# A change to a kernel

A Trainium2 kernel in raw Bass. Each change is traced through the code before it is run; then its result is given, and at the end why.

## The inputs

From the reference program:

~~~python
D_MODEL = 1024
BATCH = 1
SEQ = 256
DEPTH = 1
N_MIXERS = 4
EPS = 1e-6
CONV_WIDTH = 31
HGRN_EXPAND = 128
HGRN_HEADS = D_MODEL // HGRN_EXPAND
HGRN_CHUNK = 64
POOL_WINDOWS = (2, 4, 8, 16)
POOL_GROUPS = len(POOL_WINDOWS)
POOL_DIM = D_MODEL // POOL_GROUPS
SB_HEADS = 16
SB_HEAD_DIM = D_MODEL // SB_HEADS
SB_BLOCK = 128
MOE_GROUPS = 4
MOE_EXPERTS_PER_GROUP = 8
MOE_EXPERTS = MOE_GROUPS * MOE_EXPERTS_PER_GROUP
MOE_TOP_K = 2
MOE_HIDDEN = D_MODEL // 2
MOE_BLOCK = 128
DEPTH_2 = 2
N_A = DEPTH_2 // 2
N_B = DEPTH_2 - N_A
H_A = 16
NOPE_A = 64
ROPE_A = 32
V_A = 64
Q_LORA = 768
KV_LORA = 256
WIDTH_A = H_A * V_A
QBLOCK = 128
H_B = 16
HD_B = 64
WIDTH_B = H_B * HD_B
MOBA_BLOCK = 256
MOBA_TOPK = 3
QCHUNK = 8
THETA = 10000.0
LN_EPS = 1e-5
RMS_EPS = 1e-6
ALPHA = (2 * DEPTH_2) ** 0.25
BETA = (8 * DEPTH_2) ** (-0.25)
_drawn_inputs = setup_inputs
def setup_inputs(seed=0):
    out = dict(first_inputs(seed))
    for name, value in second_inputs(seed + 1).items():
        if name != "x":
            out[name + "_2"] = value
    return out
def setup_inputs(seed=0):
    import zlib
    import numpy as np
    out = dict(_drawn_inputs(seed))
    spreads = {}
    factors = {'ada_b': 3.007,
     'norm_mix_g': 5.403,
     'conv_b_in': 8.0,
     'conv_b_dw': 7.356,
     'conv_ln_g': 4.909,
     'conv_ln_b': 6.692,
     'moe_b_rg': 8.0,
     'moe_b_re': 8.0,
     'mla_q_norm_2': 8.0,
     'mla_kv_norm_2': 8.0}
    for name, (base, spread) in spreads.items():
        noise = np.random.default_rng([zlib.crc32(name.encode()), seed]).standard_normal(out[name].shape)
        drawn = base * np.exp(spread * noise) if base else spread * noise
        out[name] = __import__('jax').numpy.asarray(drawn.astype(out[name].dtype))
    for name, factor in factors.items():
        out[name] = (out[name] * factor).astype(out[name].dtype)
    return out
~~~

## The kernel

This version passes the check below. Parts that the changes do not touch are left out, as marked.

~~~python
from contextlib import ExitStack
import numpy as np
import concourse.bass as bass
from concourse import mybir
ALU = mybir.AluOpType
ACT = mybir.ActivationFunctionType
F32 = mybir.dt.float32
I32 = mybir.dt.int32
AX = mybir.AxisListType
P = 128
T = 256
NT = T // P
D = 1024
KD = D // P
TAPS = 31
EXPERTS = 32
GROUPS = 4
PER_GROUP = EXPERTS // GROUPS
CHOICES = GROUPS + EXPERTS
HIDDEN = 512
KF = HIDDEN // P
SLOTS_A = 2 * T
WIN = 64
PADDED = SLOTS_A + WIN
NOWHERE = SLOTS_A
BIG = 1e30
EPS = 1e-6
LN_EPS = 1e-5
ALPHA = 4 ** 0.25
HEADS = 16
NOPE, ROPE = 64, 32
QK = NOPE + ROPE
HD = 64
KQ = 768 // P
KKV = 256 // P
SCALE_A = QK ** -0.5
SCALE_B = HD ** -0.5
# ... lines 38 to 43 stand in the diff
LOOPS = EXPERTS // BODY - 1
PEELED = EXPERTS - LOOPS * BODY
FIRST = 3
PE_TAPS = (3, 3, 3, 3, 3, 3, 3, 5)
POOL_TAPS = (9, 9, 9, 9, 9, 9, 9, 8)
PRODUCTS = 3
SUMS = 3
LAST = KD - 1
PE_ORDER = (0, 1, 2, 3, 4, LAST, 5, 6)
DIAGS = 8
SPLIT = 704
PAIRS = HEADS // 2
COMBINED = (0, 1, 4, 5, 2, 3, 6, 7)
LATE = (29, 30, 31)
Y_SUMMED = 3
EARLY = 2
VALUE_PARTS = (3, 3, 3, 3, 2, 2, 0)
FILLED = 7
OUT_PARTS = {6: ((0, 0, 2),), 7: ((1, 0, 2),), 8: ((0, 2, 4), (1, 2, 4)), 9: ((0, 4, 6), (1, 4, 6))}
OUT_DONE = 6
C_IDENT, C_ONES = 0, P
TOK_GROUPS = ((0, 4), (4, 7), (7, 8))
R_STRICT, R_IOTA = 0, P
R_IOTA32 = R_IOTA
R_IOTA2 = P + SLOTS_A
R_COLS = 2 * P + SLOTS_A
A_MASK, A_COS, A_SIN = 0, T, 2 * T
A_COLS = 3 * T
B_COLS = 2 * T
# ... lines 73 to 81 left out
def two_blocks(nc, A, out):
    with ExitStack() as ctx:
# ... lines 84 to 86 left out
        def sem(name):
            if name not in sems:
                sems[name] = ctx.enter_context(nc.semaphore(name))
            return sems[name]
        R0 = RING * SLOT
        R = R0 + KD * T
        arena = sb("arena", [P, R + 13312])
        consts = sb("consts", [P, 2 * P])
        par = sb("par", [P, PAR])
        mod = sb("mod", [P, 48])
        der = sb("der", [P, 40])
        table = sb("table", [1, 4 * EXPERTS + 4], I32)
        ps = [ctx.enter_context(nc.psum_tensor(f"bank{i}", [P, 512], F32)) for i in range(8)]
        def area(off, k, n):
            return arena[:, off:off + k * n].rearrange("p (k n) -> p k n", k=k)
        ident = consts[:, C_IDENT:C_IDENT + P]
        ones = consts[:, C_ONES:C_ONES + P]
        def col(name, j=0):
            return par[:, COL[name] + j:COL[name] + j + 1]
        a1, a2 = der[:, 8:16], der[:, 16:24]
        own = der[:, 28:28 + 2 * NT * BODY].rearrange("p (b q) -> p b q", b=BODY)
        eps6, eps5 = der[:, 24:25], der[:, 25:26]
        xT = area(R0, KD, T)
        sq = area(R + 2048, KD, T)
        h = area(R + 4096, KD, T)
        u = area(R + 6144, KD, TAPS - 1 + T)
        y = area(R + 8432, KD, T)
        sg = area(R + 10480, 4, T)
        diag = area(R, DIAGS, P)
        cact = area(R + 12288, KD, 32)
        ada_rows = arena[:, R + 1024:R + 1536]
        pool_sum = area(R + 12544, SUMS, T)
        product = area(R + 11504, PRODUCTS, T)
        y_sum = sq[:, KD - 1, :]
# ... lines 121 to 133 stand in the diff
        squares, square_sums, std_tok, rstd_tok = (token_stats[:, 0:6].rearrange("p (t g) -> p t g", t=NT), token_stats[:, 8:10],
                                                   token_stats[:, 10:12], token_stats[:, 12:14])
        waste = area(R + 2048, NT, D)
        iota_down = arena[:, R + 1792:R + 1792 + EXPERTS]
        xg = area(R, KD, PADDED)
        xw = [area(R + 4608 + b * KD * WIN, KD, WIN) for b in range(BODY)]
        first_xw = arena[:, R + 4608:R + 4608 + 2 * KD * WIN].rearrange("p (e k n) -> p e k n", e=2, k=KD)
        hid = arena[0:WIN, R + 5632:R + 5632 + HIDDEN]
        extra = R + 6144
        weighted = [area(R + 10880 + b * NT * P, NT, P) for b in range(BODY)]
        y_e = arena[:, R + 11392:R + 11904]
# ... lines 145 to 151 stand in the diff
        gate = area(R + 2048, KD, T)
        v = area(R + 4096, NT, D)
        o = area(R + 6144, KD, T)
        sq2 = o
        x_raw = area(R + 8192, KD, T)
        eps_var = arena[:, R + 10240:R + 10240 + T]
        raw = area(R + 6144, 4, 2 * T)
        prob = area(R + 8192, 4, 3 * P)
        prob_t = area(R + 9728, 4, 3 * P)
        ac = arena[:, R + 11264:R + 11264 + A_COLS]
        std2 = arena[:, R + 12032:R + 12288]
        smin = area(R + 12288, 4, 2)
        ssum = area(R + 12296, 4, 2)
        srec = area(R + 12304, 4, 2)
        wrope = area(R + 12352, KD, ROPE)
        fold = arena[:, R + 12608:R + 12608 + ROPE]
        last_stats = arena[:, R + 12640:R + 12664]
        shift = arena[:, R + 12664:R + 12664 + NT]
        qb = area(QUERIES * SLOT, KD, T)
        kb = area(QUERIES * SLOT + 2048, KD, T)
        raw_b = area(KEYS * SLOT, KD, T)
        turned = area(KEYS * SLOT + 2048, KD, T)
        x_rows = area(R, NT, D)
        affine = area(KEYS * SLOT, 4, D)
        stats = area(R + 12312, NT, 20)
        def start_of(s):
            return extra if s == EXTRA else s * SLOT
        def slot(s, k=KD, n=512):
            return area(start_of(s), k, n)
# ... lines 181 to 200 left out
        for j in range(KD):
            plan(("proj1", j), j % 2)
        for g, banks in enumerate(((2, 3), (4, 7), (0, 0))):
# ... lines 204 to 260 left out
            if layer:
                plan("last", 2)
            for t in range(NT):
                for half in range(2):
                    if layer == 0:
                        plan(("back", t, half), 4 + 2 * t + half, readers=4)
        def may_fill(pe, name):
            b, _, before, _ = use[name]
            if before:
                pe.wait_ge(sem(f"bank{b}_read"), before)
            return ps[b]
        def filled(eng, name):
            b, n, _, _ = use[name]
            eng.wait_ge(sem(f"bank{b}_full"), n + 1)
            return ps[b]
        def full(name):
            return sem(f"bank{use[name][0]}_full")
        def read(name):
            return sem(f"bank{use[name][0]}_read")
        def moved(eng, name):
            b, _, _, after = use[name]
            eng.wait_ge(sem(f"bank{b}_read"), after)
        def partly_moved(eng, name, n):
            b, _, before, _ = use[name]
            eng.wait_ge(sem(f"bank{b}_read"), before + n)
        def adds_before(m):
            j = next(c for c in range(KD) if m < sum(POOL_TAPS[:c + 1]))
            return m - j if m > sum(POOL_TAPS[:j]) else m - j + 1
        def adds_through(j):
            return sum(POOL_TAPS[:j + 1]) - (j + 1)
        def rows_of(i):
            return arena[:, R + 4608:R + 5120] if i == 10 else ada_rows
        def whole(s, n=SLOT):
            return arena[:, s * SLOT:s * SLOT + n]
        chunks = []
        def chunk(name, s, parts, last):
# ... lines 297 to 304 stand in the diff
                chunk((kind, n), s, [(whole(s), A["w_glu"][n])], ("glu_g", 2 * n + 1))
            else:
                chunk((kind, n), s, [(whole(s), A["w_conv_out"][n])], ("proj1", 4 * n + 3))
        CHUNKS_A = len(chunks)
        loads = []
        for e in range(EXPERTS):
            loads += [("gate", e), ("up", e)] + ([("down", e - 1)] if e else [])
        loads.append(("down", EXPERTS - 1))
        MATRIX = {"gate": 0, "up": 1, "down": 2}
# ... lines 314 to 320 stand in the diff
                follows[name] = loads[n - RING - int(n > JOIN)]
                home[name] = home[follows[name]]
        back = [name for name in loads[-RING - 1:] if home[name] != EXTRA]
        assert [home[name] for name in back[RING_C:]] == [QUERIES, KEYS]
        def next_c():
            return home[back[(len(chunks) - CHUNKS_A) % RING_C]]
        for n in range(2):
            s = next_c()
            chunk(("cq", n), s, [(whole(s), A["w_cq"][n])], ("cq", 4 * n + 3))
        for n in range(2):
            s = next_c()
            chunk(("gate", 0, n), s, [(whole(s), A["w_gate_a"][n])], ("gate", 0, 4 * n + 3))
        s = next_c()
        chunk("ukv", s, [(whole(s), A["w_ukv"][0])], ("v1", 1, 1))
        for n in range(4):
            s = next_c()
            chunk(("uq", n), s, [(whole(s, KQ * 384), A["w_uq"][n])], ("qr", n))
        for n in range(2):
            s = next_c()
            chunk(("wo", 0, n), s, [(whole(s), A["w_out_a"][n])], ("out", 0, 1, n))
        for kind, w in (("kv", A["w_kv"]), ("in", A["w_in_b"])):
            for n in range(4):
                s = next_c()
                if n < 2:
                    last = ("raw", int(kind == "in"), 4 * n + 3)
                else:
                    last = ("v2", 1, n - 2) if kind == "kv" else ("gate", 1, 4 * n - 5)
                chunk((kind, n), s, [(whole(s), w[n])], last)
        for n in range(2):
            s = next_c()
            chunk(("wo", 1, n), s, [(whole(s), A["w_out_b"][n])], ("out", 1, 1, n))
        landed, place, count = {}, {}, [0] * (RING + 1)
        first_half, halves_landed = {}, [0] * (RING + 1)
        def in_halves(name):
            kind, e = follows.get(name, ("down", 0))
            return (kind != "down" and e < FIRST) or (name[0] != "down" and name[1] in LATE)
        for i, (name, s, parts, _) in enumerate(chunks):
            if i == CHUNKS_A:
                for of in loads:
                    count[home[of]] += 16
                    landed[of] = count[home[of]]
                    if in_halves(of):
                        halves_landed[home[of]] += 16
                        first_half[of] = halves_landed[home[of]]
            count[s] += 16 * len(parts)
            landed[name], place[name] = count[s], s
        assert {place["cq", 0], place["wo", 1, 1]}.isdisjoint({QUERIES, KEYS})
        def arrived(eng, name):
            eng.wait_ge(sem(f"slot{place[name]}"), landed[name])
            return place[name]
        gu_full, silu_done, hid_ready = sem("gate_up_full"), sem("silu_done"), sem("hidden_ready")
        t_full, t_moved = sem("turned_full"), sem("turned_moved")
        y_full, y_moved, win_ready = sem("down_full"), sem("down_moved"), sem("window_ready")
        GU_BANK, Y_BANK, T_BANK = ps[0], ps[1], ps[3]
        ACC = ps[4:8]
        C_T = BODY
        expert_w = [A["w_expert_gate"], A["w_expert_up"], A["w_expert_down"]]
        def overflow(eng):
            eng.wait_ge(sem("table_ready"), 1)
            most = eng.value_load(table[0:1, EXPERTS:EXPERTS + 1], min_val=0, max_val=T)
            return most > WIN
        S_P1, S_P2, S_W1, S_W2 = 1000, 1002, 1004, 1006
        block = ctx.enter_context(nc.Block())
        @block.sync
        def _(sp):
            def load(i):
                _, s, parts, _ = chunks[i]
                for dst, src in parts:
                    sp.dma_start(dst, src).then_inc(sem(f"slot{s}"), 16)
            sp.dma_start(par[:, :], A["vectors"]).then_inc(sem("par_in"), 16)
            sp.dma_start(consts[:, :], A["k_base"]).then_inc(sem("consts_in"), 16)
            sp.dma_start(arena[:, R0:R], A["x_columns"]).then_inc(sem("x_in"), 16)
            rows, at = SLOT // 4, place["glu", 0] * SLOT
            for i in range(4):
# ... lines 395 to 404 stand in the diff
            def load_matrix(name, lo=0, n=SLOT):
                kind, e = name
                s = home[name]
                src = expert_w[MATRIX[kind]][e:e + 1].rearrange("e p n -> p (e n)")
# ... lines 409 to 415 stand in the diff
                name = loads[n]
                if n == JOIN:
                    filled(sp, ("gather", 1, KD - 1))
                    load_matrix(name)
                    n += 1
                    continue
                before = follows[name]
                pair = loads[n:n + 2]
                if name[0] == "gate" and name[1] in LATE:
                    released(before)
                    released(follows[pair[1]])
                    for lo in (0, SLOT // 2):
                        for of in pair:
                            load_matrix(of, lo, SLOT // 2)
                    n += 2
                elif before[0] == "gate" and before[1] < FIRST:
                    sp.wait_ge(sem("gate_up_half"), before[1] + 1)
                    for of in pair:
                        load_matrix(of, 0, SLOT // 2)
                    released(before)
                    for of in pair:
                        load_matrix(of, SLOT // 2, SLOT // 2)
                    n += 2
                else:
                    released(before)
                    load_matrix(name)
                    n += 1
            with sp.If(overflow(sp)):
                sp.wait_ge(y_full, EXPERTS)
                with sp.Fori(0, EXPERTS) as e:
                    sp.wait_ge(sem("over_done"), e * 3 + 1)
                    for m in range(3):
                        sp.dma_start(whole(m), expert_w[m][bass.ds(e, 1)].rearrange("e p n -> p (e n)")) \
                            .then_inc(sem("over_in"), 16)
                sp.wait_ge(sem("over_done"), 3 * EXPERTS + 1)
            for i in range(CHUNKS_A, len(chunks)):
                n = i - CHUNKS_A
                s = chunks[i][1]
                if n >= RING_C:
                    filled(sp, chunks[i - RING_C][3])
                else:
                    released(back[n])
                load(i)
            sp.wait_ge(sem("turned"), 2 * KD)
            for layer in range(2):
                for at, name in ((0, "ln_g_2"), (1, "ln_b_2")):
                    sp.dma_start(affine[:, 2 * layer + at, :], A[name][layer:layer + 1, :].broadcast_to((P, D))) \
                        .then_inc(sem("affine_in"), 16)
            for t in range(NT):
                for side, lo, hi in (("left", 0, SPLIT), ("right", SPLIT, D)):
                    sp.wait_ge(sem(f"out_{side}"), t + 1)
                    sp.dma_start(out[0, t * P:(t + 1) * P, lo:hi], x_rows[:, t, lo:hi]) \
                        .then_inc(sem("out_done"), 16)
            sp.wait_ge(sem("out_done"), 16 * 2 * NT)
        @block.gpsimd
        def _(pool):
# ... lines 472 to 474 left out
            for c in range(KD):
                j = PE_ORDER[c]
                for w in range(PE_TAPS[j]):
                    if made >= DIAGS:
                        pool.wait_ge(sem("diag_used"), made - DIAGS + 1)
                    pool.tensor_scalar(diag[:, made % DIAGS, :], ident, col("conv_w_dw", w * KD + j), 0.0,
                                       ALU.mult, ALU.add).then_inc(sem("diag_ready"), 1)
                    made += 1
                total_ = pool_sum[:, c % SUMS, :]
                if c >= SUMS:
                    pool.wait_ge(sem("sums_used"), c - SUMS + 1)
                for i in range(1, POOL_TAPS[c]):
                    pool.wait_ge(sem("product_ready"), added + i + 1)
                    if i == 1:
                        left = product[:, added % PRODUCTS, :]
                    else:
                        pool.wait_ge(sem("pool_added"), added + i - 1 - c)
                        left = total_
                    pool.tensor_tensor(total_, left, product[:, (added + i) % PRODUCTS, :], ALU.add) \
                        .then_inc(sem("pool_added"), 1)
                added += POOL_TAPS[c]
                if c == Y_SUMMED:
                    moved(pool, ("conv", 0))
                    moved(pool, ("conv", 1))
                    pool.tensor_tensor(y_sum, y[:, 0, :], y[:, 1, :], ALU.add).then_inc(sem("y_summed"), 1)
                if c == Y_SUMMED + 1:
                    moved(pool, ("conv", 2))
                    pool.wait_ge(sem("y_summed"), 1)
                    pool.tensor_tensor(y_sum, y_sum, y[:, 2, :], ALU.add).then_inc(sem("y_summed"), 1)
# ... lines 504 to 513 stand in the diff
                pool.tensor_copy(own[:, b, :].unsqueeze(2), ranks[:, :, bass.ds(e, 1)]).then_inc(sem("own_ready"), 1)
# ... lines 515 to 521 stand in the diff
                ranks = small[:, 0:P].rearrange("p (q e) -> p q e", q=2 * NT)
# ... lines 523 to 529 stand in the diff
            first_window(1)
            for half in range(2):
                for j in range(KD):
                    moved(pool, ("gather", half, j))
            with pool.Fori(1, LOOPS) as it:
                for b in range(BODY):
                    pool.wait_ge(t_full, it * BODY + (b + 1))
                    window(it * BODY + b, 0, b, win_ready)
            for b in range(PEELED):
                pool.wait_ge(t_full, LOOPS * BODY + b + 1)
                window(LOOPS * BODY + b, 0, b, win_ready)
            pool.sem_inc(sem("over_done"), 1)
            with pool.If(overflow(pool)):
                pool.wait_ge(sem("combined"), 1)
                with pool.Fori(0, EXPERTS) as e:
                    pool.wait_ge(sem("over_in"), e * 48 + 48)
                    for r in range(1, 4):
                        pool.wait_ge(sem("over_done"), e * 3 + r)
                        window(e, r, 0, sem("over_window"))
            added = [0]
            def add_squares(ready, base, first, n):
                for k in range(1, n):
                    pool.wait_ge(sem(ready), base + k + 1)
                    if added[0]:
                        pool.wait_ge(sem("squares_added"), added[0])
                    pool.tensor_tensor(sq2[:, first, :], sq2[:, first, :], sq2[:, first + k, :], ALU.add) \
                        .then_inc(sem("squares_added"), 1)
                    added[0] += 1
            add_squares("squared3", 0, 0, KD)
            add_squares("squared5", 0, 0, KQ)
# ... lines 560 to 608 left out
        def _(act):
# ... lines 610 to 647 left out
                    act.activation(product[:, m % PRODUCTS, :], u[:, j, w:w + T], ACT.Copy,
                                   scale=col("conv_w_dw", w * KD + j)).then_inc(sem("product_ready"), 1)
                    made[0] += 1
            sigmoid(0)
            for j in range(KD):
                before = 4 if j < KD - 1 else 2
                products(j, 0, before)
                if j < KD - 1:
                    sigmoid(j + 1)
                else:
                    ada_row(4, 0, 2)
                products(j, before, POOL_TAPS[j])
                if j >= 2 and j < KD - 1:
                    convolved(j - 2)
            convolved(5)
            ada_row(6, 2, 2)
            convolved(6)
            act.wait_ge(sem("sums_used"), KD)
            bank = ps[use["late"][0]]
            act.activation(y[:, LAST, :], bank[:, 0:T], ACT.Copy).then_inc(read("late"), 1)
            act.activation(std[:, 0:1], eps6, ACT.Sqrt)
            for j in range(KD):
                act.wait_ge(sem("centred1"), j + 1)
                act.activation(sq[:, j, :], y[:, j, :], ACT.Square).then_inc(sem("squared1"), 1)
            norm_std("var1", D, eps6)
            for j in range(KD):
                act.wait_ge(sem("normed1"), j + 1)
                act.activation(h[:, j, :], y[:, j, :], ACT.Silu, bias=col("conv_ln_b", j)) \
                    .then_inc(sem("act_ready"), 1)
# ... lines 677 to 683 stand in the diff
                lo, hi = TOK_GROUPS[g]
                bank = filled(eng, ("tok", 1 if g == 2 else t, g))
                at = t * P if g == 2 else 0
                return bank[:, at:at + (hi - lo) * P]
            for g in range(3):
                if g == 1:
                    act.activation(std_tok[:, 0:1], eps6, ACT.Sqrt)
                for t in range(NT):
                    bank = tok_bank(act, t, g)
                    act.activation(waste[:, t, TOK_GROUPS[g][0] * P:TOK_GROUPS[g][1] * P], bank, ACT.Square,
                                   accum_out=squares[:, t, g:g + 1]).then_inc(sem("squares_ready"), 1)
            act.wait_ge(sem("square_sums"), 1)
            act.activation(std_tok, square_sums, ACT.Sqrt, bias=eps6, scale=1.0 / D).then_inc(sem("std_tok"), 1)
            act.wait_ge(sem("rstd_tok"), 1)
            for g in range(3):
                lo, hi = TOK_GROUPS[g]
                for t in range(NT):
                    bank = tok_bank(act, t, g)
                    act.activation(h2_tok[:, t, lo * P:hi * P], bank, ACT.Copy, scale=rstd_tok[:, t:t + 1]) \
                        .then_inc(sem("tok_moved"), 1)
            ada_row(10, 2, 2)
            act.wait_ge(sem("group_shifted"), 1)
            act.activation(small[:, 80:88], small[:, 80:88], ACT.Exp).then_inc(sem("group_exp"), 1)
            act.wait_ge(sem("pair_shifted"), 1)
            act.activation(small[:, 88:90], small[:, 88:90], ACT.Exp).then_inc(sem("pair_exp"), 1)
            for j in range(KD):
                name = ("first", j)
                bank = filled(act, name)
                act.activation(first_xw[:, :, j, :], bank[:, 0:2 * WIN].rearrange("p (e n) -> p e n", e=2), ACT.Identity,
# ... lines 713 to 754 left out
            act.dma_start(ac, A["k_mla"]).then_inc(sem("mla_in"), 16)
            act.dma_start(arena[:, R + 12352:R + 12352 + KD * ROPE], A["w_rope"][0]).then_inc(sem("wrope_in"), 16)
# ... lines 757 to 850 left out
            act.dma_start(ac[:, A_COS:A_COS + B_COLS], A["k_moba"]).then_inc(sem("moba_in"), 16)
# ... lines 852 to 869 left out
        def _(pe):
# ... lines 871 to 878 left out
            def project(name, w, lo, m, rhs, k0=0, n=T, at=0, part=0, tiles=KD, done=True, ready=None,
                        order=range(KD)):
                bank = ps[use[name][0]]
                for i, k in enumerate(order[0:tiles]):
# ... lines 883 to 913 left out
            def keep_busy(bank, n):
                for _ in range(n):
# ... lines 916 to 1011 left out
            def proj1(j):
                w = slot(arrived(pe, ("proj1", j // 4)))
                may_fill(pe, ("proj1", j))
                project(("proj1", j), w, (j % 4) * P, P, h,
                        ready=(lambda k: pe.wait_ge(sem("act_ready"), k + 1)) if j == 0 else None)
            def token_major(g):
                lo, hi = TOK_GROUPS[g]
                for t in range(NT):
                    bank = may_fill(pe, ("tok", t, g)) if g < 2 or t == 0 else ps[use["tok", t, g][0]]
                    at = t * P if g == 2 else 0
                    for j in range(lo, hi):
                        moved(pe, ("proj1", j))
# ... lines 1024 to 1027 left out
            def logits(first, last):
                bank = may_fill(pe, "logit_rows") if first == 0 else ps[use["logit_rows"][0]]
                pe.wait_ge(sem("wr2_ready"), 1)
                for k in range(first, last):
                    moved(pe, ("proj1", k))
                    mm = pe.matmul(bank[0:CHOICES, 0:T], wr2[:, k, :], xT[:, k, :], start=(k == 0), stop=(k == KD - 1))
                if last == KD:
                    mm.then_inc(full("logit_rows"), 1)
            for j in range(4):
                proj1(j)
            ada_columns(8, 0, 2, 2 * P)
            proj1(4)
            token_major(0)
            proj1(5)
            pe.wait_ge(sem("router_in"), 32)
            bank = may_fill(pe, "shift_row")
            for k in range(KD):
                pe.matmul(bank[0:1, 0:CHOICES], mod[:, 24 + k:25 + k], wr[:, k, :], start=(k == 0), stop=False)
            pe.matmul(bank[0:1, 0:CHOICES], ones[0:1, 0:1], brow, start=False, stop=True) \
                .then_inc(full("shift_row"), 1)
            proj1(6)
            bank = may_fill(pe, "shift_all")
            moved(pe, "shift_row")
            pe.matmul(bank[:, 0:CHOICES], ones[0:1, :], shift_row, start=True, stop=True).then_inc(full("shift_all"), 1)
            logits(0, 4)
            proj1(7)
            logits(4, 7)
            token_major(1)
            token_major(2)
            logits(7, KD)
            bank = may_fill(pe, "logit")
            moved(pe, "logit_rows")
            for t in range(NT):
                mm = pe.transpose(bank[:, t * 64:t * 64 + CHOICES], logit_rows[:, t * P:(t + 1) * P],
                                  ident[0:CHOICES, 0:CHOICES])
            mm.then_inc(full("logit"), 1)
            bank = may_fill(pe, "rank")
            ada(10, 2)
            keep_busy(bank, 1)
# ... lines 1067 to 1073 stand in the diff
                      skip_group_check=True)
            pe.matmul(bank[:, EXPERTS:2 * EXPERTS], ones, picked[0], start=False, stop=True,
                      skip_group_check=True).then_inc(full("rank"), 1)
            bank = may_fill(pe, "count")
            for t in range(NT):
                mm = pe.matmul(bank[:, 0:EXPERTS], ones, picked[t], start=(t == 0), stop=(t == NT - 1))
            mm.then_inc(full("count"), 1)
            for j in range(KD):
                name = ("first", j)
                bank = may_fill(pe, name)
                if j == 0:
                    pe.wait_ge(sem("tok_moved"), 2 * len(TOK_GROUPS))
                    keep_busy(bank, 1)
                for t in range(NT):
                    pe.wait_ge(sem("first_sel"), t + 1)
                    mm = pe.matmul(bank[:, 0:2 * WIN], h2_tok[:, t, j * P:(j + 1) * P], first_sel[:, t, :],
                                   start=(t == 0), stop=(t == NT - 1))
                mm.then_inc(full(name), 1)
            def gather(half):
                for j in range(KD):
                    name = ("gather", half, j)
                    bank = may_fill(pe, name)
                    for t in range(NT):
                        pe.wait_ge(sem("sel_ready"), t + 1)
                        mm = pe.matmul(bank[:, 0:T], h2_tok[:, t, j * P:(j + 1) * P],
                                       sel[:, t, half * T:(half + 1) * T], start=(t == 0), stop=(t == NT - 1))
                    mm.then_inc(full(name), 1)
            pe.wait_ge(sem("bank0_read"), BEFORE_EXPERTS[0])
            def gate_up(b, wu, wg, ready=None, ks=range(KD)):
                for k in ks:
# ... lines 1104 to 1109 left out
            def turn(b):
                for t in range(NT):
                    lo = KF * WIN + t * P
                    pe.transpose(T_BANK[:, lo:lo + P], weighted[b][:, t, :], ident)
# ... lines 1114 to 1132 left out
            def landed_first(name):
                if name in first_half:
                    pe.wait_ge(sem(f"half{home[name]}"), first_half[name])
                else:
                    landed_whole(name)
            def landed_whole(name):
                pe.wait_ge(sem(f"slot{home[name]}"), landed[name])
            def begin(e, b, first=False):
# ... lines 1141 to 1143 left out
                for kind in ("gate", "up"):
                    landed_first((kind, e))
                wu, wg = slot(home["up", e]), slot(home["gate", e])
# ... lines 1147 to 1154 left out
                for kind in ("gate", "up"):
                    if (kind, e) in first_half:
                        landed_whole((kind, e))
                gate_up(b, wu, wg, ready, range(KD // 2, KD)).then_inc(gu_full, 1)
            def finish(e, b, second=False, third=False):
# ... lines 1160 to 1169 left out
                w = slot(home[name], KF, D)
# ... lines 1171 to 1208 left out
            for n in range(2):
                w = slot(arrived(pe, ("cq", n)))
                for j in range(4 * n, 4 * n + 4):
                    may_fill(pe, ("cq", j))
                    project(("cq", j), w, (j % 4) * P, P, x_raw,
                            ready=(lambda k: pe.wait_ge(sem("x_raw"), k + 1)) if j == 0 else None,
                            order=COMBINED if j == 0 else range(KD))
# ... lines 1216 to 1409 left out
            for n, kind in enumerate(("kv", "in")):
                for j in range(KD):
                    if j % 4 == 0:
                        w = slot(arrived(pe, (kind, j // 4)))
# ... lines 1414 to 1418 left out
                if n == 0:
                    w = slot(arrived(pe, (kind, 2)))
# ... lines 1421 to 1427 left out
                    arrived(pe, (kind, 3))
                else:
                    for j in range(KD):
                        if j % 4 == 0:
                            w = slot(arrived(pe, (kind, 2 + j // 4)))
# ... lines 1433 to 1444 left out
        def _(dve):
            steps = [0]
            def then(ins):
                steps[0] += 1
                ins.then_inc(sem("vector_step"), 1)
# ... lines 1450 to 1505 left out
            def tap(j, i):
                to, w, side = ps[use[("conv", j)][0]][:, 0:T], PE_TAPS[j] + POOL_TAPS[j] + i, j % 2
                done = sem("tap_odd" if side else "tap_even")
                if i == 0:
# ... lines 1510 to 1513 left out
                    ins = dve.tensor_scalar(to, u[:, j, w:w + T], col("conv_w_dw", w * KD + j), col("conv_b_dw", j),
                                            ALU.mult, ALU.add)
                else:
                    dve.wait_ge(done, taps_done[side])
                    ins = dve.scalar_tensor_tensor(out=to, in0=u[:, j, w:w + T], scalar=col("conv_w_dw", w * KD + j),
                                                   in1=to, op0=ALU.mult, op1=ALU.add)
                if w == TAPS - 1:
                    ins.then_inc(sem("chain_odd" if side else "chain_even"), 1)
                else:
                    ins.then_inc(done, 1)
# ... lines 1524 to 1542 left out
                moved(dve, ("conv", j))
                dve.scalar_tensor_tensor(out=y[:, j, :], in0=bank[:, 0:T], scalar=-1.0 / D, in1=y[:, j, :],
                                         op0=ALU.mult, op1=ALU.add).then_inc(sem("centred1"), 1)
            modulation(6)
            dve.wait_ge(sem("centred1"), KD)
            rstd = rstd_of("var1")
            for j in range(KD):
                dve.scalar_tensor_tensor(out=y[:, j, :], in0=y[:, j, :], scalar=col("conv_ln_g", j), in1=rstd,
                                         op0=ALU.mult, op1=ALU.mult).then_inc(sem("normed1"), 1)
            for j in range(KD):
                bank = filled(dve, ("proj1", j))
                dve.scalar_tensor_tensor(out=xT[:, j, :], in0=bank[:, 0:T], scalar=mod[:, 16 + j:17 + j],
                                         in1=xT[:, j, :], op0=ALU.mult, op1=ALU.add) \
                    .then_inc(read(("proj1", j)), 1)
                if j == 4:
                    modulation(8)
                    then(dve.scalar_tensor_tensor(out=a2, in0=mod[:, 32:40], scalar=1.0,
                                                  in1=par[:, COL["norm_ffn_g"]:COL["norm_ffn_g"] + 8],
                                                  op0=ALU.add, op1=ALU.mult))
                    dve.wait_ge(sem("router_in"), 32)
                    dve.tensor_tensor(wr2, wr, a2.unsqueeze(2).broadcast_to((P, KD, CHOICES)), ALU.mult) \
                        .then_inc(sem("wr2_ready"), 1)
                if j == 5:
                    bank = filled(dve, "shift_row")
                    dve.tensor_copy(shift_row, bank[0:1, 0:CHOICES]).then_inc(read("shift_row"), 1)
                if j == 6:
                    bank = filled(dve, "shift_all")
                    dve.tensor_copy(shift_all, bank[:, 0:CHOICES]).then_inc(read("shift_all"), 1)
            def tmp(at, n, e):
                return small[:, at:at + n * e].rearrange("p (t e) -> p t e", t=n)
# ... lines 1573 to 1579 stand in the diff
            dve.wait_ge(sem("squares_ready"), 2 * len(TOK_GROUPS))
            dve.tensor_reduce(square_sums, squares, AX.X, ALU.add).then_inc(sem("square_sums"), 1)
            dve.wait_ge(sem("std_tok"), 1)
            dve.reciprocal(rstd_tok, std_tok).then_inc(sem("rstd_tok"), 1)
            dve.wait_ge(sem("rstd_tok"), 1)
            bank = filled(dve, "logit")
            moved(dve, "shift_all")
            dve.wait_ge(sem("iota_down"), 1)
            logit = tmp(0, NT, CHOICES)
            for t in range(NT):
                ins = dve.scalar_tensor_tensor(out=logit[:, t, :], in0=bank[:, t * 64:t * 64 + CHOICES],
                                               scalar=rstd_tok[:, t:t + 1], in1=shift_all, op0=ALU.mult, op1=ALU.add)
                if t == 0:
                    ins.then_inc(sem("first_logit"), 1)
            ins.then_inc(read("logit"), 1)
            dve.wait_ge(sem("first_logit"), 1)
            moved(dve, "logit")
            gmax, m1, m2, mn = small[:, 72:74], small[:, 74:76], small[:, 76:78], small[:, 78:80]
            def first_max(values, n, most, cand, picked):
                then(dve.tensor_reduce(most, values, AX.X, ALU.max))
                for t in range(NT):
                    ins = dve.scalar_tensor_tensor(out=cand[:, t, :], in0=values[:, t, :], scalar=most[:, t:t + 1],
                                                   in1=iota_down[:, 0:n], op0=ALU.is_equal, op1=ALU.mult)
                    if t < NT - 1:
                        ins.then_inc(sem("first_half"), 1)
                        first[0] += 1
                then(ins)
                dve.wait_ge(sem("first_half"), first[0])
                then(dve.tensor_reduce(mn, cand, AX.X, ALU.min))
                then(dve.tensor_tensor(picked, cand, wide(mn, n), ALU.is_equal))
# ... lines 1610 to 1612 left out
            glog, elog = logit[:, :, 0:GROUPS], logit[:, :, GROUPS:CHOICES]
# ... lines 1614 to 1630 left out
            iota = rc[:, R_IOTA:R_IOTA + SLOTS_A]
# ... lines 1632 to 1693 left out
            dve.tensor_copy(table[0:1, :], row).then_inc(sem("table_ready"), 1)
# ... lines 1695 to 1794 left out
            def query_add(g, b, first, last):
                q, turn = raw[:, b, 0:T], raw[:, b, T:2 * T]
                dve.wait_ge(sem("q_cos"), g + 1)
                for c in range(first, last):
                    part = slice(ROPE * c, ROPE * (c + 1))
                    ins = dve.tensor_tensor(qh[NOPE:QK, 4 * g + c, :], q[part], turn[part], ALU.add)
                if last == 4:
                    ins.then_inc(sem("q_ready"), 1)
# ... lines 1803 to 1862 left out
            def residual(name, x, parts):
# ... lines 1864 to 1868 left out
                for at, part in parts:
                    ins = dve.bn_stats(at, x[:, part])
                then(ins)
# ... lines 1872 to 1922 left out
            for n in range(2):
                for j in range(KD):
# ... lines 1925 to 1927 left out
                    for lo in range(0, P, half_hd):
                        to = lo + half_hd if lo % HD == 0 else lo - half_hd
                        ins = dve.tensor_tensor(turned[to:to + half_hd, j, :], bank[lo:lo + half_hd, 0:T],
                                                ac[lo:lo + half_hd, A_SIN:A_SIN + T], ALU.mult)
                        if lo < P - half_hd:
                            steps[0] += 1
                            ins.then_inc(sem("vector_step"), 1)
                    ins.then_inc(read(name), 1)
# ... lines 1936 to 1946 left out
def laid_out(a):
    vectors = [a[name].reshape(-1, P).T for name, _ in VECTORS]
# ... lines 1949 to 1953 left out
    out = {
# ... lines 1955 to 1957 left out
        "w_router": tiles(np.concatenate([a["moe_w_rg"][0], a["moe_w_re"][0]], 1), CHOICES),
# ... lines 1959 to 1973 left out
    for name in ("gate", "up", "down"):
        w = a["moe_w_" + name][0]
        out["w_expert_" + name] = w.reshape(EXPERTS, -1, P, w.shape[2]).transpose(0, 2, 1, 3) \
            .reshape(EXPERTS, P, SLOT)
    return {name: np.ascontiguousarray(v) for name, v in out.items()}
def shape_constants():
# ... lines 1980 to 1999 left out
    return {"k_base": base, "k_route": route, "k_mla": mla, "k_moba": moba}
def kernel(**inputs):
# ... lines 2002 to 2004 left out
    arrays, A = {}, {}
# ... lines 2006 to 2008 left out
    for name, a in given.items():
        arrays[f"in_{name}"] = a
        A[name] = nc.dram_tensor(f"in_{name}", a.shape, mybir.dt.from_np(a.dtype), kind="ExternalInput").ap()
    out = nc.dram_tensor("out_0", (1, T, D), F32, kind="ExternalOutput").ap()
    two_blocks(nc, A, out)
    r = run_bass_kernel_spmd(nc, [arrays], core_ids=[0])
    return r.results[0]["out_0"]
~~~

## The check

Each version is built for the chip and then run in the instruction-level simulator with its race detector on. The run must end, and the outputs must be finite and agree with the reference within bounds. A version can fail by a data race, a semaphore race, a deadlock, NaN or inf, wrong values, a read of memory that it has not written, or a refusal by the build. The simulator fills memory that was never written with NaN and refuses most reads of bytes that still belong to an earlier tile.

## Change 1, to the kernel above

~~~diff
--- before.py
+++ after.py
@@ -38,6 +38,7 @@
 SLOT = 4096
 RING = 10
 EXTRA, JOIN = RING, 14
+EARLY_EXTRA, EARLY_AT = ("proj1", 1), 5
 RING_C = 8
 SCRATCH = 256
 BODY = 2
@@ -121,13 +122,14 @@
         std = arena[:, R + 1536:R + 1536 + T]
         h2_tok = area(R + 6432, NT, D)
         sel = area(R + 8480, NT, SLOTS_A)
-        rc = arena[:, R + 9600:R + 9600 + R_COLS]
+        rc = arena[:, R:R + R_IOTA2]
+        iota2 = arena[:, R + 10240:R + 10240 + P]
         small = arena[:, R + 10368:R + 11392]
         wr_in = arena[:, R + 11392:R + 11392 + KD * CHOICES]
         wr = wr_in.rearrange("p (k n) -> p k n", k=KD)
         brow = arena[0:1, R + 11392 + KD * CHOICES:R + 11392 + (KD + 1) * CHOICES]
         logit_rows = small[0:CHOICES, 640:640 + T]
-        wr2 = area(R + 6144, KD, CHOICES)
+        wr2 = area(R + 12944, KD, CHOICES)
         first_sel = area(R + 11392, NT, 2 * WIN)
         shift_row, shift_all = small[0:1, 940:940 + CHOICES], small[:, 900:900 + CHOICES]
         token_stats = arena[:, R + 12928:R + 12944]
@@ -145,7 +147,7 @@
         turned_e = [arena[:, R + 11904 + b * 512:R + 12416 + b * 512] for b in range(BODY)]
         hid_t = [a[:, 0:KF * WIN].rearrange("p (f n) -> p f n", f=KF) for a in turned_e]
         comb = [a[:, KF * WIN:512] for a in turned_e]
-        QUERIES, KEYS = 4, 5
+        QUERIES, KEYS = 3, 4
         qh = area(QUERIES * SLOT, HEADS, T)
         kh = area(KEYS * SLOT, HEADS, T)
         cq = area(R, KQ + KKV, T)
@@ -297,8 +299,13 @@
             chunks.append((name, s, parts, last))
         order = [("ada", i) for i in range(4)] + [("glu", i) for i in range(4)] \
             + [("ada", i) for i in range(4, 10)] + [("proj1", 0), ("proj1", 1), ("ada", 10), ("ada", 11)]
-        for i, (kind, n) in enumerate(order):
-            s = i % RING
+        ring_chunks = []
+        for kind, n in order:
+            if (kind, n) == EARLY_EXTRA:
+                s = EXTRA
+            else:
+                s = len(ring_chunks) % RING
+                ring_chunks.append((kind, n))
             if kind == "ada":
                 chunk((kind, n), s, [(whole(s), A["w_ada"][n])], ("ada", n if n < 4 else n - n % 2))
             elif kind == "glu":
@@ -314,7 +321,7 @@
         home, follows = {}, {}
         for n, name in enumerate(loads):
             if n < RING:
-                home[name] = (CHUNKS_A + n) % RING
+                home[name] = (len(ring_chunks) + n) % RING
             elif n == JOIN:
                 home[name] = EXTRA
             else:
@@ -395,10 +402,13 @@
                 load(i)
                 sp.dma_start(arena[:, at + rows * i:at + rows * (i + 1)], A["w_glu"][0][:, rows * i:rows * (i + 1)]) \
                     .then_inc(sem(f"glu_rows{i}" if i < 3 else f"slot{place['glu', 0]}"), 16)
-            for i in range(5, CHUNKS_A):
+            index = {name: i for i, (name, _, _, _) in enumerate(chunks)}
+            def read_by(i):
+                filled(sp, chunks[index[ring_chunks[i]]][3])
+            for i in range(5, len(ring_chunks)):
                 if i >= RING:
-                    filled(sp, chunks[i - RING][3])
-                load(i)
+                    read_by(i - RING)
+                load(index[ring_chunks[i]])
             def released(name):
                 kind, e = name
                 sp.wait_ge(y_full if kind == "down" else gu_full, e + 1)
@@ -409,7 +419,10 @@
                 sp.dma_start(arena[:, start_of(s) + lo:start_of(s) + lo + n], src[:, lo:lo + n]) \
                     .then_inc(sem(f"slot{s}" if lo + n == SLOT else f"half{s}"), 16)
             for n in range(RING):
-                filled(sp, chunks[CHUNKS_A - RING + n][3])
+                if n == EARLY_AT:
+                    sp.wait_ge(sem("act_ready"), KD)
+                    load(index[EARLY_EXTRA])
+                read_by(len(ring_chunks) - RING + n)
                 load_matrix(loads[n])
             n = RING
             while n < len(loads):
@@ -504,10 +517,9 @@
             pool.wait_ge(sem("diag_used"), made)
             pool.wait_ge(sem("pool_added"), adds_through(LAST))
             filled(pool, ("proj1", KD - 1))
-            pool.wait_ge(sem("squares_ready"), 2 * len(TOK_GROUPS))
+            pool.wait_ge(sem("table_ready"), 1)
             pool.memset(xg[:, :, SLOTS_A:PADDED], 0.0).then_inc(sem("pad_ready"), 1)
             pool.wait_ge(sem("pad_ready"), 1)
-            pool.wait_ge(sem("table_ready"), 1)
             def window(e, r, b, ready):
                 place = e if r == 0 else e + (4 + EXPERTS * r)
                 ranks = small[:, P * r:P * (r + 1)].rearrange("p (q e) -> p q e", q=2 * NT)
@@ -515,7 +527,7 @@
                 pool.wait_ge(sem("own_ready"), e + 1 if r == 0 else e * 3 + (EXPERTS + r))
                 at = pool.value_load(table[0:1, bass.ds(place, 1)], min_val=0, max_val=SLOTS_A)
                 for t in range(NT):
-                    pool.tensor_scalar(weighted[b][:, t, :], rc[:, R_IOTA2:R_IOTA2 + P], own[:, b, t:t + 1],
+                    pool.tensor_scalar(weighted[b][:, t, :], iota2, own[:, b, t:t + 1],
                                              own[:, b, NT + t:NT + t + 1], ALU.is_equal, ALU.mult)
                 pool.tensor_copy(xw[b], xg[:, :, bass.ds(at, WIN)]).then_inc(ready, 1)
             def first_window(e):
@@ -523,7 +535,7 @@
                 pool.tensor_copy(own[:, e, :].unsqueeze(2), ranks[:, :, e:e + 1]).then_inc(sem("own_ready"), 1)
                 pool.wait_ge(sem("own_ready"), e + 1)
                 for t in range(NT):
-                    ins = pool.tensor_scalar(weighted[e][:, t, :], rc[:, R_IOTA2:R_IOTA2 + P], own[:, e, t:t + 1],
+                    ins = pool.tensor_scalar(weighted[e][:, t, :], iota2, own[:, e, t:t + 1],
                                              own[:, e, NT + t:NT + t + 1], ALU.is_equal, ALU.mult)
                 ins.then_inc(win_ready, 1)
             first_window(0)
@@ -677,7 +689,8 @@
             filled(act, ("mod", 4))
             ada_row(8, 0, 2)
             act.wait_ge(sem("act_ready"), KD)
-            act.dma_start(rc, A["k_route"]).then_inc(sem("route_in"), 16)
+            act.dma_start(rc, A["k_route"][:, 0:R_IOTA2]).then_inc(sem("route_in"), 16)
+            act.dma_start(iota2, A["k_route"][:, R_IOTA2:R_COLS]).then_inc(sem("route_in"), 16)
             act.dma_start(brow, A["router_bias"]).then_inc(sem("router_in"), 16)
             act.dma_start(wr_in, A["w_router"][0]).then_inc(sem("router_in"), 16)
             def tok_bank(eng, t, g):
@@ -1067,7 +1080,7 @@
             ada_columns(10, 2, 2, 2 * P)
             keep_busy(bank, 1)
             pe.wait_ge(sem("chosen"), 1)
-            pe.wait_ge(sem("route_in"), 16)
+            pe.wait_ge(sem("route_in"), 32)
             strict = rc[:, R_STRICT:R_STRICT + P]
             picked = [small[:, 384 + EXPERTS * t:384 + EXPERTS * (t + 1)] for t in range(NT)]
             pe.matmul(bank[:, 0:2 * EXPERTS], strict, small[:, 384:384 + 2 * EXPERTS], start=True, stop=False,
@@ -1573,7 +1586,7 @@
             def wide(a, n):
                 return a.unsqueeze(2).broadcast_to((P, NT, n))
             iota32 = rc[:, R_IOTA32:R_IOTA32 + EXPERTS]
-            dve.wait_ge(sem("route_in"), 16)
+            dve.wait_ge(sem("route_in"), 32)
             dve.tensor_scalar(iota_down, iota32, -2.0 * EXPERTS, None, ALU.add).then_inc(sem("iota_down"), 1)
             bank = filled(dve, "logit_rows")
             dve.tensor_copy(logit_rows, bank[0:CHOICES, 0:T]).then_inc(read("logit_rows"), 1)
~~~

### Trace

1. The hunks in order.
 - Constants: `EARLY_EXTRA, EARLY_AT = ("proj1", 1), 5`.
 - Views: `rc` moves to R..R+640. `iota2` is a view of its own at R+10240..R+10368. `wr2` moves to R+12944..R+13232.
 - `QUERIES, KEYS` become 3, 4.
 - Chunk table: `("proj1", 1)` takes slot EXTRA, and the others cycle through `ring_chunks`.
 - `home` starts from `len(ring_chunks)`.
 - SP: loads go by `ring_chunks`, and the early load is issued in the tail at n = 5 after `act_ready`.
 - GpSimd: the pad memset waits for `table_ready` in place of `squares_ready`; both window builders read `iota2`.
 - ACT: `route_in` now comes from two DMAs.
 - PE and DVE: both waits on `route_in` become 32.

2. Slot arithmetic. The order has 18 chunks: ada0-3, glu0-3, ada4-9, proj1 0, proj1 1, ada10, ada11. `ring_chunks` has 17. Indices 0..14 keep slots 0..9, 0..4; ada10 goes to slot 5 and ada11 to slot 6. `home` for loads 0..9 is (17+n)%10 = 7, 8, 9, 0, 1, 2, 3, 4, 5, 6. The tail calls `read_by(7 + n)`: glu3 (slot 7), ada4 (8), ada5 (9), ada6 (0), ada7 (1), ada8 (2), ada9 (3), proj1 0 (4), ada10 (5), ada11 (6). Every expert load lands in the slot whose last reader was waited for. This closes.

3. Does the assert `[home[name] for name in back[RING_C:]] == [QUERIES, KEYS]` hold? With 96 loads, n = 85..95 form `back`. For n > 14 a load follows n-11. Reduced that way, 85..90 trace to the homes of loads 8, 9, 0, 1, 2, 3; 91 is EXTRA; 92..95 trace to 4, 5, 6, 7. The last two homes are those of loads 6 and 7, (17+6)%10 = 3 and 4. The assert holds, and the first eight homes exclude 3 and 4.

4. Can the early load deadlock? Before n = 5, SP waits for glu3 and for ada4 to ada7, all used on the convolution side. It then waits for `act_ready` at 8, which ACT raises from `normed1`. PE needs chunk proj1 1 only at `proj1(4)`; ada8 to ada11 and proj1 0 were already issued in the ring loop. No cycle shows. `count` has RING + 1 = 11 entries, so slot 10 counts 16 for the early chunk and 32 for the load at JOIN.

5. Where does the early load write? The chunk line is `chunk((kind, n), s, [(whole(s), A["w_conv_out"][n])], ("proj1", 4 * n + 3))`, with s = EXTRA = 10. The helper, untouched by the diff, is `return arena[:, s * SLOT:s * SLOT + n]`. So `whole(10)` is columns 40960..45056. `R0 = RING * SLOT` is 40960 and R = 40960 + 8*256 = 43008. The destination is therefore all of `xT` (40960..43008) plus R..R+2048. It is not the extra slot: only `start_of` maps EXTRA to `extra = R + 6144`, and `whole` does not call it. `load_matrix` does use `start_of`, so the load at JOIN is unaffected.

6. Who touches those bytes at that time? The DMA is issued by SP once `sp.wait_ge(sem("act_ready"), KD)` passes. From the same event PE finishes `proj1(0)`, and DVE runs `scalar_tensor_tensor(out=xT[:, j, :], ... in1=xT[:, j, :])` for j = 0..3, waiting only for `filled(dve, ("proj1", j))`. Banks proj1 0..3 need chunk proj1 0, not proj1 1, so nothing makes these wait for `slot10`. SP in turn does not wait for DVE. PE `token_major(0)` comes after `proj1(4)` and so after `slot10`, but the DVE updates for j = 0..3 have no such link.
 A second pair: ACT issues `act.dma_start(rc, A["k_route"][:, 0:R_IOTA2])` into R..R+640, also after `act_ready` at 8, on another queue. Both DMAs write R..R+640 with no wait between them. The Trainium skill's page on DMA says nothing orders DMAs across the 16 engines, and that only a waited completion semaphore gives an order.
 A third: `ada_rows` at R+1024..R+1536 lies under the same DMA. PE reads row data at `ada_columns(8, 0, 2, 2 * P)`, before `proj1(4)` waits on `slot10`; the body of that helper is left out.

7. What does PE read? `slot(arrived(pe, ("proj1", j // 4)))` gives `area(start_of(10), ...)`, R+6144..R+10240. Those bytes hold the dead `u` and `y`, which are finite. So `proj1(4..7)` would multiply by stale activations, and `xT` would be partly weights. The numbers would be wrong even without the unordered accesses.

8. Remaining places. Had the chunk landed at `extra`, would it meet live data? `u` and `y` are consumed by the time `act_ready` is 8. `h2_tok` (R+6432) is written after `rstd_tok`, which needs all six `squares_ready`, and the last of those follows `proj1(7)` through `token_major(2)`. That placement would be sound.

9. `wr2` at R+12944 lies inside `pool_sum` (R+12544..R+13312) and after `token_stats`, which ends at R+12944. DVE writes it after `router_in` at 32, whose DMAs ACT issues after waiting for `sums_used` at KD and for `act_ready`. It ends below R+13312. Closed.

10. `rc` against `diag` (R..R+1024): the diagonals were read for the convolution banks before `centred1` and hence before `act_ready`. Closed for that pair. The pad memset writes R+512..R+576, now inside `iota`. It waits for `table_ready`, but whether DVE's last read of `iota` precedes that increment lies in lines 1632 to 1693, which are left out. No finding rests on it.

11. `route_in`: two DMAs add 32, and the printed waits ask for 32, the full count. GpSimd reaches `iota2` through `table_ready`, which DVE raises after its own wait on `route_in`. Closed.

12. Weighing. The build has no visible reason to refuse: the destination `[P, 4096]` is in bounds, since the arena ends at R+13312. The slots, the assert and the waits hold. The decisive fault is `whole(EXTRA)`, which puts a large DMA onto live `xT` and onto `rc`. Two sets of accesses are unordered on every schedule: this DMA against DVE's `xT` updates for j = 0..3, and this DMA against ACT's `rc` DMA. Both come before any output can be compared. The wrong weights from step 7 are a second certain fault, but they show only at the comparison. The forecast is that the race detector stops the run at the early load, with wrong values as the fallback.

Verdict before the run: it fails with a data race (chance of passing: 3 in 100).

### Result

The version failed with a data race.

~~~text
RaceCondition: Single-core race (core 0)
WRITE(arena) without proper synchronization with prior op WRITE(arena) which is Activation instruction #126, but this WRITE is only synchronized with Activation instructions through #125. The current op is SDMA packets on HWDGE queue of SP (qSPDynamicHW) engines 0,1,2,3,4,5,6,7,8,9,10,11,12,13,14,15 (#28 on engine 0).
Prior Instruction I-1368 : ACT Activation wait:S[bank6_full]>=5 out=[dt.float32@arena_set+44032:[[56320, 128], [1, 256]]] in=[dt.float32@bank6_set:[[512, 128], [1, 256]], 0, 1, 0] func=ActivationFunctionType.Copy  update:S[bank6_read]++1
Current Instruction I-93 :  SP DMACopy wait:S[act_ready]>=8 out=[dt.float32@arena_set+40960:[[56320, 128], [1, 4096]]] in=[dt.float32@in_w_conv_out_set+524288:[[4096, 128], [1, 4096]]] queue=qSPDynamicHW mode=Copy oob_is_err=True cce_op=AluOpType.bypass single_packet=False ant_dge_precooked=True  update:S[slot10]+=16
~~~

## Trying a fix

Step 5 found the fault. SP's DMA starts at 40960 and covers 4096 columns. ACT's prior Copy writes 256 at 44032, which is R+1024, the `ada_rows` bytes of step 6. The Copy is #126; `act_ready` orders ACT only through #125. `whole` must address EXTRA through `start_of`.

~~~diff
--- before.py
+++ after.py
@@ -294,5 +294,5 @@
             return arena[:, R + 4608:R + 5120] if i == 10 else ada_rows
         def whole(s, n=SLOT):
-            return arena[:, s * SLOT:s * SLOT + n]
+            return arena[:, start_of(s):start_of(s) + n]
         chunks = []
         def chunk(name, s, parts, last):
~~~

The early chunk now lands at R+6144..R+10240, where PE's `slot` reads it and where `u` and `y` are consumed by `act_ready` 8. It ends where `iota2` starts, and `xT`, `rc` and `ada_rows` lie outside it. Other slots keep their addresses. The main remaining risk is step 10: the pad memset overwrites part of `iota`, and its order after DVE's last read rests on left-out lines. A pass is likely. Chance of passing: 80 in 100.

The patched version passed the check.

The run confirms that the new address closes the reported race and that the outputs then agree; the patched version was not run on a chip. It cures the fault: slots below `EXTRA` keep their addresses, no wait is added, and the early load keeps its place in SP's program; only its destination moves. The pass also raised nothing against the pad memset, whose order against `iota` the forecast left open. The other hunks passed only together, so none is proven alone.

## Why change 1 failed

The rule, from the message: a write must be ordered after an earlier write to the same bytes. Before the change `("proj1", 1)` had index 15 in `order` and took slot 5, for which `whole` and `start_of` give the same columns.

The Copy is likely `ada_row(8, 0, 2)`, which ACT issues after its eight `act_ready` increments; its body is left out.

The race hid a second fault of the same line: the writer's and the reader's address of a chunk must agree. A chip would be harmed too (not run): the DMA overwrites live `xT`, and PE would multiply by stale `u` and `y`.

The trace in hindsight. The forecast of a data race was right, and step 5 decided it.

Step 6 came close to the reported pair. It saw `ada_rows` under the DMA but spoke of the PE read, while the message names an ACT write to those columns. Step 12 then ranked `xT` and the `rc` DMA instead; no run shows those pairs.

Step 7 saw the second fault, which is absent from the patched version. The patched version keeps the early load, the new homes, the moved `rc` and `wr2` and the `route_in` count, and its pass agrees with steps 2, 3, 4, 8, 9 and 11. Step 10's doubt about `iota` rested on left-out lines; the simulator pass raised nothing there. That step gives the memset's columns for the first of the eight rows of `xg` only; the others follow at a stride of 576.

To carry over. When a change gives a chunk a special slot number that lies outside the regular ring, check that every helper turning a slot into an address, the writer's as well as the reader's, maps that number to the same columns.
